# A change to a kernel

A Trainium2 kernel in raw Bass. Each change is traced through the code before it is run; then its result is given, and at the end why.

## The inputs

From the reference program:

~~~python
D_MODEL = 1024
BATCH = 1
SEQ = 512
DEPTH = 1
MEM_LEN = 256
HG_HEADS = 4
HG_KEY_DIM = 128
HG_VAL_DIM = 128
HG_KW = HG_HEADS * HG_KEY_DIM
HG_VW = HG_HEADS * HG_VAL_DIM
HG_CHUNK = 64
ATT_Q_HEADS = 8
ATT_KV_HEADS = 2
ATT_GROUP = ATT_Q_HEADS // ATT_KV_HEADS
ATT_HEAD_DIM = 64
ATT_QW = ATT_Q_HEADS * ATT_HEAD_DIM
ATT_KVW = ATT_KV_HEADS * ATT_HEAD_DIM
WINDOW = 128
ATT_BLOCK = 128
ROPE_THETA = 500000.0
ROT_DIM = ATT_HEAD_DIM // 4
MEM_HEADS = 4
MEM_HEAD_DIM = D_MODEL // MEM_HEADS
D_FF = 2816
CONV_WIDTH = 3
NORM_EPS = 1e-6
IN_SPLITS = (HG_KW, HG_KW, HG_KW, HG_VW, HG_VW, ATT_QW, ATT_KVW, ATT_KVW, D_MODEL, D_MODEL)
IN_COLS = sum(IN_SPLITS)
SPLIT_IDX = [int(c) for c in np.cumsum(IN_SPLITS)[:-1]]
CHUNK = 64
Q_BLOCK = 128
EPS = 1e-6
MLA_HEADS = 8
MLA_NOPE = 64
MLA_ROPE = 32
MLA_V = 64
MLA_Q_RANK = 384
MLA_KV_RANK = 256
ROPE_BASE = 10000.0
MLA_WIDTH = MLA_HEADS * MLA_V
DSA_HEADS = 8
DSA_HEAD_DIM = 64
DSA_WIDTH = DSA_HEADS * DSA_HEAD_DIM
def setup_inputs(seed=0):
    out = dict(first_inputs(seed))
    for name, value in second_inputs(seed + 1).items():
        if name != "x":
            out[name + "_2"] = value
    return out
def setup_inputs(seed=0):
    import zlib
    import numpy as np
    out = dict(_drawn_inputs(seed))
    spreads = {}
    factors = {'norm_mix': 4.625,
     'lower_bounds': 3.299,
     'hg_norm': 6.87,
     'attn_sink': 8.0,
     'norm_mem': 8.0,
     'norm_mem_kv': 8.0,
     'norm_ffn': 3.68,
     'conv_b': 8.0,
     'final_norm': 2.766,
     'norm_g_2': 4.432,
     'g_q_lat_2': 8.0,
     'g_kv_lat_2': 8.0}
    for name, (base, spread) in spreads.items():
        noise = np.random.default_rng([zlib.crc32(name.encode()), seed]).standard_normal(out[name].shape)
        drawn = base * np.exp(spread * noise) if base else spread * noise
        out[name] = __import__('jax').numpy.asarray(drawn.astype(out[name].dtype))
    for name, factor in factors.items():
        out[name] = (out[name] * factor).astype(out[name].dtype)
    return out
~~~

## The kernel

This version passes the check below. Parts that the changes do not touch are left out, as marked.

~~~python
from contextlib import ExitStack
import numpy as np
import concourse.bass as bass
from concourse import mybir
F32, F32R, I32 = mybir.dt.float32, mybir.dt.float32r, mybir.dt.int32
ACT = mybir.ActivationFunctionType
ALU = mybir.AluOpType
AX = mybir.AxisListType
P = 128
S = 512
ST = S // P
D = 1024
DC = D // P
MEM = 256
EPS = 1e-6
# ... lines 16 to 28 left out
ROT_HALF = 8
RUN = 32
# ... lines 31 to 38 left out
IDXW_SCALE = IDX_HEADS ** -0.5
# ... lines 40 to 42 left out
TOEP = 640
# ... lines 44 to 52 left out
RAW_AT, TURN_AT = [0, 1, 3, 5], [2, 4, 6, 7]
MIX = [1, 1, 1, 0] * (DC // 2)
MEM_HEAD = [1, 1, 1, 1, 1, 0, 1, 0]
# ... lines 56 to 63 stand in the diff
    ("q_lat", [1] * 3), ("c_kv", [1] * 2), ("q_idx", [1] * 2), ("small", [1]),
    ("z_a", [1] * 4), ("uq", [1, 0] * 3), ("ukv_k", [1, 0, 0, 0]), ("ukv_v", [1, 0, 0, 0]),
    ("q_b", [1] * 4), ("k_b", [1] * 4), ("v_b", VALUES), ("z_b", [1] * 4),
    ("a_mix", MIX), ("b_mix", MIX), ("out2", [1] * DC),
]
FIRST, ENDS = {}, []
_slots = 0
for _name, _need in STREAM:
    FIRST[_name] = len(ENDS)
# ... lines 73 to 77 left out
def running(table):
    at, n = {}, 0
    for name, count in table:
# ... lines 81 to 88 stand in the diff
                    ("mem_out", DC), ("ffn", DC), ("hidden", FC), ("mix2", DC), ("q_lat", 3),
                    ("c_kv", 2), ("y_a", 4), ("y_b", 4), ("merged2", DC)])
IN_BANKS = {SPLIT[n] + c for n in ("mix", "merged", "memory", "mem", "ffn", "hidden", "mix2", "q_lat", "c_kv", "merged2")
# ... lines 92 to 94 left out
SQUARE, _ = running([(n, CHUNKS[n]) for n in NORMS])
ADDED, _ = running([(n, CHUNKS[n] - 1) for n in NORMS])
TURNED, _ = running([(f"head{h}", 1) for h in range(HG_HEADS)] + [("v_a", 1)] + [(f"mem{h}", 2) for h in range(MEM_HEADS)]
                    + [("v_b", 4)])
SILU, _ = running([("q_r", 4), ("g_r", 4), ("z_a", 4), ("z_b", 4)])
HALF_DONE, _ = running([("rec_mix", DC // 2), ("att_mix", DC // 2), ("uq", 3), ("ukv_k", 3), ("ukv_v", 3),
                        ("a_mix", DC // 2), ("b_mix", DC // 2)])
ROTATE, _ = running([("first", 5), ("second", 3)])
def band(i):
    return max(0, i - 1), min(ST, i + 2)
def causal(i):
    return 0, i + 1
KINDS = {
    "window": dict(heads=[0, 4, 1, 5, 2, 6, 3, 7], keys=band, per_round=8, banks=1, out="att", group=2),
    "memory": dict(heads=list(range(MEM_HEADS)), keys=lambda i: (0, 2), per_round=4, banks=2, out="mem_out", group=1),
    "mla": dict(heads=list(range(8)), keys=causal, per_round=8, banks=1, out="y_a", group=2),
    "dsa": dict(heads=list(range(8)), keys=causal, per_round=8, banks=1, out="y_b", group=2),
# ... lines 112 to 149 left out
VEC, VEC_COLS = running([
    ("norm_mix", 8), ("norm_mem", 8), ("norm_mem_kv", 8), ("norm_ffn", 8), ("final_norm", 8),
# ... lines 152 to 159 stand in the diff
AT_D, COLS_D = running(CONST_D)
def build(nc, stream, xT, memT, pos, vecs, ident_d, const_r, const_a, const_d, sink_d, relb_d, gvec, x1_d, out_d):
    with ExitStack() as ctx:
        def sem(name):
            return ctx.enter_context(nc.semaphore(name))
# ... lines 165 to 169 left out
        def place(name, shape, dt=F32, at=None):
            size = 4 * int(np.prod(shape[1:]))
            off = aligned(size) if at is None else at
            assert off + size <= 229344, (name, off + size)
            if at is None:
# ... lines 175 to 185 left out
        ones = place("ones", [P, P])
# ... lines 187 to 202 left out
        ycol = place("ycol", [P, ST])
# ... lines 204 to 215 left out
        qa = place("qa", [P, 4, S])
        ka = place("ka", [P, S], at=sums0)
        va = place("va", [P, ST, P])
        cosA = place("cosA", [P, S])
        sinA = place("sinA", [P, S])
# ... lines 221 to 248 left out
        wide = place("wide", [P, 2, S], at=sums0)
# ... lines 250 to 305 left out
        qp = place("qp", [P, 2, S])
# ... lines 307 to 311 left out
        kp = place("kp", [P, S])
        ki = place("ki", [P, S])
        pk = place("pk", [P, S], at=rl0)
# ... lines 315 to 323 left out
        mtD = place("mtD", [P, DC, S])
        sgD = place("sgD", [P, 2, S], at=rl0)
# ... lines 326 to 332 stand in the diff
        def bank(b):
            return pair[b // 2][:, S * (b % 2):S * (b % 2) + S]
# ... lines 335 to 341 left out
        def c_a(name, a, b):
            return cA[:, AT_A[name] + a:AT_A[name] + b]
        def c_r(name, a=0, b=P):
            return cR[:, AT_R[name] + a:AT_R[name] + b]
        def c_d(name, a, b):
            return cD[:, AT_D[name] + a:AT_D[name] + b]
        landed = [sem(f"landed{i}") for i in range(RAW)]
        high_done = sem("high_done")
        split_done = sem("split_done")
        multiplied = sem("multiplied")
        freed = [sem("freed0"), sem("freed1")]
        phase = sem("phase")
        ld_vec, ld_a, ld_pos, ld_mem, ld_d, ld_toep, st_gvec, st_out = (
            sem(n) for n in ("ld_vec", "ld_a", "ld_pos", "ld_mem", "ld_d", "ld_toep", "st_gvec", "st_out"))
        scale_out = sem("scale_out")
        ones_set, borders, angles, waves, spreads, widened, tables, lb_diff, lb_exp = (
            sem(n) for n in ("ones_set", "borders", "angles", "waves", "spreads", "widened", "tables", "lb_diff", "lb_exp"))
        ld_late = [sem(f"ld_late{h}") for h in range(4)]
        ld_x = [sem(f"ld_input{i}") for i in range(DC // 2)]
        half_done = sem("half_done")
        ld_r, st_x1, ld_x1 = sem("ld_r"), sem("st_x1"), sem("ld_x1")
        dve_own = sem("dve_own")
        sq_made, sq_added, sum_done, std_made, r_made = (
            sem(n) for n in ("sq_made", "sq_added", "sum_done", "std_made", "r_made"))
        v_turned = sem("v_turned")
        nt_made, nh_made, nl_made = sem("nt_made"), sem("nh_made"), sem("nl_made")
# ... lines 368 to 374 stand in the diff
        rep_done, rep_out, kpz_made = sem("rep_done"), sem("rep_out"), sem("kpz_made")
        sc_done, masked, s_made = sem("sc_done"), sem("masked"), sem("s_made")
        cross_done, cross_out, o_done, o_out = (sem(n) for n in ("cross_done", "cross_out", "o_done", "o_out"))
        o_sq, o_sum, o_std, o_diag, o_wide = (sem(n) for n in ("o_sq", "o_sum", "o_std", "o_diag", "o_wide"))
        conv_made, fsg_made = sem("conv_made"), sem("fsg_made")
        a_sc, a_max, a_neg, a_exp, a_prob, a_turn, a_pt, a_pv = (
            sem("a_" + n) for n in ("sc", "max", "neg", "exp", "prob", "turn", "pt", "pv"))
        t_sc, t_relu, t_acc = sem("t_sc"), sem("t_relu"), sem("t_acc")
        gv_done, gv_out = sem("gv_done"), sem("gv_out")
        gains_made, eps_set, uh_made, ul_made = (sem(n) for n in ("gains_made", "eps_set", "uh_made", "ul_made"))
        def out_of_bank(eng, g):
            eng.wait_ge(freed[g % 2], g // 2 + 1)
# ... lines 387 to 409 left out
        def _(pool):
            pool.memset(ones[:, :], 1.0).then_inc(ones_set, 1)
# ... lines 412 to 430 left out
        def _(pe):
            mm = nc.tensor.matmul
# ... lines 433 to 439 left out
            def norm_sum(name, width=S):
                pe.wait_ge(sq_added, ADDED[name] + CHUNKS[name] - 1)
                if NORMS.index(name):
                    pe.wait_ge(std_made, NORMS.index(name))
                mm(bank(7)[:, :width], ones[:, :], sums[:, :width], start=True, stop=True).then_inc(sum_done, 1)
# ... lines 445 to 449 left out
            def open_bank(g):
                if g >= 2:
                    out_of_bank(pe, g - 2)
                return bank(g % 2)
# ... lines 454 to 474 left out
            def turn_chunk(stage, raw, at, k, tiles=ST):
                out_of_bank(pe, FIRST[stage] + raw)
                out = open_bank(FIRST[stage] + at)
# ... lines 478 to 487 left out
            def halves(stage, first, n_slots, k_n, xs, then=None):
                for s in range(n_slots):
                    g = FIRST[stage] + first(s)
                    r = open_slot()
                    for half in range(2):
                        out = open_bank(g + half)
                        for k in range(k_n):
                            last = three(out, weight(r, k_n * half + k), xs[k], k == 0, k == k_n - 1)
                        if half == 0:
                            last.then_inc(half_done, 1)
# ... lines 498 to 513 stand in the diff
                else:
                    turn_chunk(f"head{h}", 3, 4, TURNED[f"head{h}"])
            def half_step(h, half):
                g = FIRST[f"head{h}"] + 3
                if half == 0:
                    open_bank(g)
                    open_slot()
                r = (n_slot[0] - 1) % SPL
                for k in range(4 * half, 4 * half + 4):
                    last = three(bank(g % 2), weight(r, k), n_parts[k], k == 0, k == DC - 1)
                if half:
                    last.then_inc(multiplied, 1)
            def token_sums(heads, out):
                for n, (h, i) in enumerate((h, i) for h in heads for i in range(ST)):
                    last = mm(out[:, n:n + 1], kk[:, 0, h, P * i:P * i + P], ones[:, 0:1], start=True, stop=True)
                last.then_inc(o_sum, 1)
            def token_scales(heads):
                for h in heads:
                    pe.wait_ge(o_diag, h + 1)
                    mm(bank((5, 6, 7, 4)[h]), ones[:, :], kk[:, 1, h, :], start=True, stop=True).then_inc(o_wide, 1)
            def recurrence(beside):
                def sums_of(out, d, i, m, first=True, last=True):
                    mm(out, lftH[:, d, i, :], m, start=first, stop=False)
# ... lines 537 to 574 left out
                def tile_scores(h, i):
# ... lines 576 to 588 left out
                    mm(pair[3][:, P * LEVELS:], kfb[:, cs], qT[:, h, cs], start=True, stop=True).then_inc(sc_done, 1)
                def cross_scores(h):
# ... lines 591 to 597 left out
                    for j in range(ST):
# ... lines 599 to 601 left out
                        mm(out[:, P * t:P * t + P], e[:, near_k[j]:near_k[j] + P], e[:, near_q[t]:near_q[t] + P], start=True, stop=True)
                        f = 2 if j < 2 else 0
                        at, step = far_q[f]
                        last = mm(out[:, P * f:P * f + 2 * P].rearrange("p (t k) -> p t k", t=2), e[:, far_k[j]:far_k[j] + P],
                                  e[:, at:at + 2 * step].rearrange("p (t k) -> p t k", t=2)[:, :, :P], start=True, stop=True)
                    last.then_inc(cross_done, 1)
                def output(h):
# ... lines 609 to 614 left out
                    for j in range(ST):
                        last = mm(bank(2), vr[:, j, P * h:P * h + P], Sg[:, j, :], start=j == 0, stop=j == ST - 1)
                    last.then_inc(o_done, 1)
                turn_logs(0)
                head_step(1, 0)
                cross_decays(0)
# ... lines 621 to 627 stand in the diff
                beside(0, 0)
                for h in range(HG_HEADS):
# ... lines 630 to 638 left out
                    else:
                        project("g_first", 0, 1, n_parts)
# ... lines 641 to 661 left out
            def attention(name, terms, value, probs, turned, beside=lambda s: None, tail=lambda n: None):
                kind = KINDS[name]
                units, u0, n, group = kind["units"], kind["first"], len(kind["units"]), kind["group"]
# ... lines 665 to 717 left out
            def mix_part(stage, k, branch, i):
                gate, half = k % 4 < 2, k % 4 - 2
# ... lines 720 to 727 left out
                if i == n - 1:
                    last.then_inc(half_done if half == 0 else multiplied, 1)
# ... lines 730 to 732 left out
            def project_part(stage, c, xs, a, b):
                g = FIRST[stage] + c
                if a == 0:
                    open_bank(g)
# ... lines 737 to 751 left out
            def head_beside(h, j):
                if h + 2 < HG_HEADS:
                    head_step(h + 2, j)
                elif h + 2 == HG_HEADS and j < 4:
                    project("q_a", j, 1, n_parts)
# ... lines 757 to 770 stand in the diff
            pe.wait_ge(o_sq, HG_HEADS)
            token_sums([HG_HEADS - 1], bank(4))
            project("g_rest", 1, 1, n_parts)
            token_scales(range(HG_HEADS - 1))
            project("g_rest", 2, 1, n_parts)
# ... lines 776 to 779 left out
            pe.wait_ge(rotated, 5)
            def window_terms(h, i, keys):
                rows = slice(64 * (h // 4), 64 * (h // 4) + 64)
                return [(qa[rows, h % 4, P * i:P * i + P], ka[rows, keys])]
# ... lines 784 to 836 left out
            mm(bank(6), ones[:, :], sums2[:, :], start=True, stop=False)
            mm(bank(6), eps[:, :], sums[:, :], start=False, stop=True).then_inc(sum_done, 1)
            project("q_lat", 1, 2, u_parts)
            project("c_kv", 0, 2, u_parts)
            def relative_bias(a, b):
                rows = slice(0, REL_BUCKETS)
                mm(bank(7)[0:8, :b - a], relb[:, :], c_d("onehot", a, b)[rows, :], start=True, stop=True).then_inc(gv_done, 1)
# ... lines 844 to 847 left out
            project("small", 0, 1, n_parts)
            project("z_a", 0, 1, n_parts)
            out_of_bank(pe, FIRST["small"])
            pe.wait_ge(nl_made, SPLIT["c_kv"] + 2)
            pe.wait_ge(ld_d, 32)
            for i in range(ST):
                cs = slice(P * i, P * i + P)
                last = nc.tensor.transpose(bank(4)[:, cs], pk[:, cs], ident[:, :])
# ... lines 856 to 862 stand in the diff
                if n:
                    pe.wait_ge(t_acc, 4 * n)
                else:
                    pe.wait_ge(rep_out, 3)
                for g in range(4):
                    rows = slice(32 * g, 32 * g + 32)
                    last = mm(bank(2 + g)[:, :w], qi[rows, h4, P * i:P * i + P], ki[rows, :w], start=True, stop=True)
                last.then_inc(t_sc, 1)
            project("z_a", 1, 1, n_parts)
            pe.wait_ge(std_made, NORMS.index("c_kv") + 1)
# ... lines 873 to 876 left out
            relative_bias(S, TOEP)
# ... lines 878 to 882 left out
            halves("uq", lambda s: 2 * s, 3, 3, ql, lambda s: index_scores(3 + s))
            pe.wait_ge(nl_made, SPLIT["c_kv"] + 2)
            r = open_slot()
            for c in range(4):
                out = open_bank(FIRST["ukv_k"] + c)
                for k in range(2):
# ... lines 889 to 896 stand in the diff
                else:
                    project(stage, j, 1, n_parts)
# ... lines 899 to 905 left out
            for i in range(ST):
                out = open_bank(FIRST["ukv_v"] + i)
# ... lines 908 to 914 left out
            def mla_terms(h, i, keys):
                qs = slice(P * i, P * i + P)
                rows = head_rows(h)
                return [(qn[rows, h // 2, qs], kn[rows, h // 2, keys]),
                        (qp[rows, h // 4, qs], kpz[rows, h // 2 % 2, keys])]
# ... lines 920 to 934 left out
            project("out2", 0, DC, parts(mg2H, mg2L, DC), inputs="merged2")
            def turn_out(i, c):
                out = bank(OUT_BANK[i][c // 4])
                pe.wait_ge(gained, c + 1)
# ... lines 939 to 945 stand in the diff
            pe.wait_ge(std_made, NORMS.index("out"))
            pe.wait_ge(sq_added, ADDED["out"] + DC - 2)
# ... lines 948 to 956 left out
            out_of_bank(pe, FIRST["out2"] + DC - 1)
            for i in (2, 3):
                if i == 3:
                    pe.wait_ge(std_made, NORMS.index("out") + 1)
# ... lines 961 to 964 left out
        def _(act):
            A = nc.scalar.activation
# ... lines 967 to 979 left out
            def copy_out(stage, c, dst, cols=None, scale=1.0):
                b, free = product(stage, c)
                A(dst, b if cols is None else cols(b), ACT.Copy, scale=scale).then_inc(free, 1)
            def squares(name, x, ready, width=S, chunks=None):
                for c in range(CHUNKS[name]) if chunks is None else chunks:
# ... lines 985 to 991 left out
                    A(sq[:, a % 2, :width] if c else sums[:, :width], x[:, c, :], ACT.Square).then_inc(sq_made, 1)
            def deviation(name, width=S):
# ... lines 994 to 997 left out
                A(std[:, :width], bank(7)[:, :width], ACT.Sqrt, scale=1.0 / (P * CHUNKS[name]), bias=EPS).then_inc(std_made, 1)
# ... lines 999 to 1012 left out
            def high(name, c, dst, width=S):
                k = SPLIT[name] + c
                act.wait_ge(nt_made, k + 1)
                A(dst, split_at(k, width), ACT.Copy).then_inc(nh_made, 1)
# ... lines 1017 to 1019 left out
            def sigmoids(stage, chunks):
                for c in chunks:
# ... lines 1022 to 1025 left out
                    A(sgb[:, y % 2, :], b, ACT.Sigmoid).then_inc(sg_made, 1)
            def head_out(h, j):
                stage = f"head{h}"
                if j < 2:
                    b, free = product(stage, j)
                    A(kk[:, j, h, :], b, ACT.Sigmoid).then_inc(free, 1)
                elif j == 2:
# ... lines 1033 to 1035 left out
                    A(sgb[:, h % 2, :], b, ACT.Sigmoid).then_inc(sg_made, 1)
# ... lines 1037 to 1040 left out
            def recurrence(beside):
                two = [x[:, :].rearrange("p (b t) -> p b t", b=2) for x in pair]
                def logs(h):
                    act.wait_ge(f_made, h + 1)
                    A(lg[:, :, :], lf[:, :, :], ACT.Ln).then_inc(lf_made, 1)
                def logs_high(h):
                    act.wait_ge(lf_turned, h + 1)
                    A(lftH[:, :, :, :].rearrange("p d t k -> p (d t k)"), pair[1][:, :], ACT.Copy).then_inc(lh_made, 1)
# ... lines 1049 to 1072 left out
                A(trig[:, 1, :], rest[:, 1, :], ACT.Sin, bias=float(np.pi / 2)).then_inc(waves, 1)
# ... lines 1074 to 1076 left out
                act.wait_ge(widened, 2)
                A(sinA[:, :], bank(6), ACT.Copy).then_inc(tables, 1)
# ... lines 1079 to 1082 left out
                for h in range(HG_HEADS):
# ... lines 1084 to 1101 left out
                    if not more:
                        act.wait_ge(o_sum, 1)
                        A(ocol[:, 0:4 * h], bank(3)[:, 0:4 * h], ACT.Sqrt, scale=1.0 / P, bias=EPS).then_inc(o_std, 1)
                    act.wait_ge(o_done, h + 1)
                    A(kk[:, 0, h, :], bank(2), ACT.Square).then_inc(o_sq, 1)
                    A(qT[:, h, :], bank(2), ACT.Copy).then_inc(o_out, 1)
            def last_deviation():
                act.wait_ge(o_sum, 2)
                A(ocol[:, 12:16], bank(4)[:, 0:4], ACT.Sqrt, scale=1.0 / P, bias=EPS).then_inc(o_std, 1)
            def attention(name, probs, turned, dst, sink=False, beside=lambda s: None, tail=lambda n: None):
                kind = KINDS[name]
                units, u0, n, group = kind["units"], kind["first"], len(kind["units"]), kind["group"]
                per, banks = kind["per_round"], kind["banks"]
                turn_lag, _, out_lag = kind["lags"]
                def exponents(x):
# ... lines 1117 to 1123 left out
                    A(px, px, ACT.Exp, bias=st[:, 1:2], accum_out=st[:, 2:3]).then_inc(a_exp, 1)
                def turned_probs(x):
# ... lines 1126 to 1128 left out
                    if i == 0 and j >= 2:
                        act.wait_ge(a_pv, kind["first_head"] + j - j % group - (2 - group))
# ... lines 1131 to 1148 left out
            def mix_out(stage, k, sg, before=None):
                if k % 4 < 2:
# ... lines 1151 to 1157 left out
                    A(sg[:, c % ring, :], bk, ACT.Sigmoid).then_inc(free, 1)
# ... lines 1159 to 1181 left out
            A(lbs[:, 16:32], lbs[:, 16:32], ACT.Exp).then_inc(lb_exp, 1)
# ... lines 1183 to 1198 left out
            for c in range(4):
# ... lines 1200 to 1204 left out
                A(gs[:, c, :], gr[:, c, :], ACT.Sigmoid).then_inc(sg_made, 1)
# ... lines 1206 to 1246 left out
            for j in range(FC):
# ... lines 1248 to 1250 left out
                A(sgb[:, j % 2, :], cv[:, j % 2, :], ACT.Sigmoid).then_inc(fsg_made, 1)
# ... lines 1252 to 1255 left out
            for c in range(DC):
                out_of_bank(act, FIRST["down"] + c)
                A(uH[:, c, :], hT[:, c, :], ACT.Copy, scale=g12[:, c:c + 1]).then_inc(uh_made, 1)
                for n, total in ((0, sums), (1, sums2)):
# ... lines 1260 to 1265 left out
                    A(sq[:, a % 2, :] if c else total[:, :], hT[:, c, :], ACT.Square,
                      scale=vcol("final_norm", c) if n else 1.0).then_inc(sq_made, 1)
# ... lines 1268 to 1270 left out
            A(std[:, :], bank(6), ACT.Sqrt, scale=1.0 / D, bias=EPS * EPS).then_inc(std_made, 1)
            act.wait_ge(r_made, NORMS.index("final") + 1)
            A(bank(2), sums2[:, :], ACT.Copy).then_inc(scale_out, 1)
            A(std[:, :], bank(7), ACT.Sqrt, scale=1.0 / D, bias=EPS).then_inc(std_made, 1)
# ... lines 1275 to 1286 left out
            A(wtok[:, :, :], bank(4).rearrange("p (t k) -> p t k", k=P)[:, :, 64:64 + IDX_HEADS], ACT.Copy,
              scale=IDXW_SCALE).then_inc(rep_out, 1)
            for n, (b, dst) in enumerate(((2, ki), (3, kp))):
                act.wait_ge(rep_done, 2 + n)
                A(dst[:, :], bank(b), ACT.Copy).then_inc(rep_out, 1)
            def index_relu(n):
                w = P * (n // 2 + 2)
                act.wait_ge(t_sc, n + 1)
                for half in range(2):
                    two = pair[1 + half][:, :].rearrange("p (b t) -> p b t", b=2)[:, :, :w]
                    A(two, two, ACT.Relu, scale=IDX_SCALE).then_inc(t_relu, 1)
            sigmoids("z_a", [1])
            act.wait_ge(gv_done, 1)
            A(gv[:, :S], bank(7)[0:8, :], ACT.Copy).then_inc(gv_out, 1)
# ... lines 1301 to 1303 left out
            A(gv[:, S:], bank(7)[0:8, :TOEP - S], ACT.Copy).then_inc(gv_out, 1)
# ... lines 1305 to 1320 left out
            act.dma_start(gvec, gv[:, None, :].broadcast_to([8, P, TOEP])).then_inc(st_gvec, 16)
# ... lines 1322 to 1334 left out
            def load_bias(h, done):
                act.dma_start(toep[:, h % 4, :], bass.AP(gvec.tensor, h * P * TOEP + P - 1, [[TOEP - 1, P], [1, S]])).then_inc(done, 16)
# ... lines 1337 to 1347 left out
            barrier()
            act.dma_start(hT[:, :, :], x1_d).then_inc(ld_x1, 16)
# ... lines 1350 to 1356 stand in the diff
                A(yo[:, i, S:], bank(OUT_BANK[i][1]), ACT.Copy, scale=ycol[:, i:i + 1]).then_inc(y_right, 1)
        @block.vector
        def _(dve):
# ... lines 1360 to 1369 left out
            def product(stage, c):
                g = FIRST[stage] + c
                dve.wait_ge(multiplied, ENDS[g])
                return bank(g % 2), freed[g % 2]
# ... lines 1374 to 1394 left out
            def inverse(name, width=S):
                i = NORMS.index(name)
                dve.wait_ge(std_made, i + 1)
# ... lines 1398 to 1410 left out
            def silu(stage, chunks, dst, scale=None):
                for c in chunks:
# ... lines 1413 to 1415 left out
                    if scale is None:
                        V.tensor_tensor(dst[:, c, :], b, sg, ALU.mult).then_inc(free, 1)
# ... lines 1418 to 1434 stand in the diff
                    b, free = product(stage, c)
                    V.tensor_tensor(hT[:, c, :], b, hT[:, c, :], ALU.add).then_inc(free, 1)
# ... lines 1437 to 1458 left out
            def recurrence():
# ... lines 1460 to 1539 left out
                def start(h):
                    keys(h)
                    out_of_bank(dve, FIRST[f"head{h}"] + 2)
# ... lines 1543 to 1548 left out
                logs_low(0)
                spread_waves()
                start(0)
# ... lines 1552 to 1558 stand in the diff
                        dve.wait_ge(tables, 2)
                        for c in (0, 1):
                            out_of_bank(dve, FIRST[f"head{2 + c}"] + 2)
# ... lines 1562 to 1575 left out
                    if h + 2 < HG_HEADS:
                        queries(h + 2)
                    select(h, 3)
# ... lines 1579 to 1585 stand in the diff
                own(V.reciprocal(ocol[:, cols], ocol[:, cols]))
                for h in heads:
                    for i in range(ST):
# ... lines 1589 to 1603 left out
            def rotary_angles():
                pi = float(np.float32(3.1415925))
# ... lines 1606 to 1612 left out
                src = ang[:, None, :].broadcast_to([P, 2, RUN])
                for piece in (PI_A, PI_B, PI_C):
                    own(V.scalar_tensor_tensor(out=rest[:, :, :], in0=turn[:, :, :], scalar=-piece, in1=src,
                                               op0=ALU.mult, op1=ALU.add))
                    src = rest[:, :, :]
# ... lines 1618 to 1620 left out
            def spread_waves():
                dve.wait_ge(waves, 1)
                dve.wait_ge(ld_a, 48)
                for n in range(2):
                    V.tensor_tensor(wide[:, n, :].rearrange("p (c j) -> p c j", j=RUN),
                                    trig[:, n, None, :].broadcast_to([P, S // RUN, RUN]),
                                    c_a("spread", 0, S).rearrange("p (c j) -> p c j", j=RUN), ALU.mult).then_inc(spreads, 1)
            def cosines():
                dve.wait_ge(widened, 2)
                V.tensor_scalar(cosA[:, :], bank(7), vcol("still", 0), None, ALU.add).then_inc(tables, 1)
            def attention(name, x_buf, scale, mask, hi, lo, bias=None, sink=False, gate=None,
                          beside=lambda s: None, tail=lambda n: None):
                kind = KINDS[name]
                units, u0, n, group = kind["units"], kind["first"], len(kind["units"]), kind["group"]
                per, banks = kind["per_round"], kind["banks"]
                out_lag = kind["lags"][2]
                def row_max(x):
# ... lines 1638 to 1643 left out
                    sx, src, by = x_buf[:, u % 4, :w], bank(2 + u % 2)[:, :w], scale
                    if bias is not None:
                        own(V.scalar_tensor_tensor(out=sx, in0=src, scalar=scale, in1=bias(h, i),
                                                   op0=ALU.mult, op1=ALU.add))
                        src, by = sx, 1.0
# ... lines 1649 to 1667 left out
                for s in range(steps + out_lag + 3):
# ... lines 1669 to 1678 left out
                    if 0 <= y < n and y % per == per - 1:
                        rnd = y // per
                        for bk in range(banks):
# ... lines 1682 to 1684 left out
                            src = bank(6 + (rnd % 2 if banks == 1 else bk))
                            if gate is None:
                                V.tensor_copy(out, src).then_inc(nt_made, 1)
                            else:
                                V.tensor_tensor(out, src, gate[:, c, :], ALU.mult).then_inc(nt_made, 1)
# ... lines 1690 to 1702 left out
            def first_branch(stage, c, sg, mt):
                mix_branch(stage, c, sg, lambda c, src, g, free:
                           V.tensor_tensor(mt[:, c, :], src, g, ALU.mult).then_inc(free, 1))
            def merge(stage, sg, mt, name, hi, lo, beside=lambda p: None):
                def use(c, src, g, free):
                    out = open_split(name, c)
                    V.tensor_tensor(bank(2 + c % 2), src, g, ALU.mult).then_inc(free, 1)
# ... lines 1710 to 1807 left out
            V.memset(eps[:, :], EPS).then_inc(eps_set, 1)
# ... lines 1809 to 1823 left out
            dve.wait_ge(std_made, NORMS.index("final") + 1)
# ... lines 1825 to 1847 left out
            inverse("c_kv")
            norm("c_kv", ckv, "g_kv_lat_2", ckH, ckL)
# ... lines 1850 to 1856 stand in the diff
            silu("z_a", [1], za)
            at = {1: 0, 2: 2 * P, 3: 5 * P}
# ... lines 1859 to 1864 left out
            def index_sum(n):
# ... lines 1866 to 1868 left out
                for k in range(4):
# ... lines 1870 to 1873 left out
                    V.scalar_tensor_tensor(out=acc, in0=bank(2 + k)[:, :w], scalar=wtok[:, i, h:h + 1],
                                           in1=acc if h else c_d("causal", S - w, S),
# ... lines 1876 to 1891 left out
                    top_keys(1, r)
                index_sum(n)
# ... lines 1894 to 1900 stand in the diff
            barrier()
            def causal_mask(i):
                return c_d("causal", S - P * (i + 1), S)
# ... lines 1904 to 1936 left out
            dve.wait_ge(std_made, NORMS.index("out") + 1)
            V.reciprocal(ycol[:, :], ycol[:, :]).then_inc(r_made, 1)
            dve.wait_ge(r_made, NORMS.index("out") + 1)
            for i in range(ST):
                dve.wait_ge(y_turned, i + 1)
                V.tensor_scalar(yo[:, i, :S], bank(OUT_BANK[i][0]), ycol[:, i:i + 1], None, ALU.mult).then_inc(y_left, 1)
def level_constants():
    out = {n: np.zeros((P, LQ), np.float32) for n in ("Df", "Db")}
    masks = np.zeros((P, 8, P), np.float32)
    u = np.arange(P)
# ... lines 1947 to 1962 left out
    s, t = u[:, None], u[None, :]
    out["Pf"], out["Uf"] = s <= t, s > t
# ... lines 1965 to 1980 stand in the diff
    k, t = np.arange(P)[:, None], np.arange(S)[None, :]
    c["spread"] = t // RUN == k % (S // RUN)
    c["pick"] = np.zeros((P, P))
# ... lines 1984 to 1995 stand in the diff
    nb, exact = REL_BUCKETS // 2, REL_BUCKETS // 4
    n = np.abs(rel)
    far = np.log(np.maximum(n, 1).astype(np.float32) / np.float32(exact)) / np.log(REL_MAX / exact) * (nb - exact)
    far = np.minimum(exact + far.astype(np.float32).astype(np.int32), nb - 1)
    bucket = (rel > 0) * nb + np.where(n < exact, n, far)
    onehot = np.zeros((P, TOEP), np.float32)
    onehot[bucket, np.arange(TOEP)] = 1.0
# ... lines 2003 to 2009 stand in the diff
    k, n = w.shape
    x = w.reshape(k // P, P, n // P, P).transpose(2, 1, 0, 3).reshape(n // P, P, k)
    if pad_to is not None:
        x = np.concatenate([x, np.zeros((n // P, P, pad_to - k), w.dtype)], 2)
    return x
def wide(w):
    return np.concatenate([w, np.zeros((w.shape[0], P - w.shape[1]), w.dtype)], 1)
def weight_stream(a):
    SLOT = BLK * P
    def per_slot(x, count):
        n, p, k = x.shape
        x = x.reshape(n // count, count, p, k).transpose(0, 2, 1, 3).reshape(n // count, p, count * k)
        return np.concatenate([x, np.zeros((n // count, p, SLOT - count * k), x.dtype)], 2)
# ... lines 2023 to 2029 left out
    q_r, fz_f, fz_b, i_r, g_r, q_a, k_a, v_a, gate_r, gate_a = np.split(w, cuts, 1)
    q_a = q_a.reshape(D, 2, 4, 64).transpose(0, 2, 1, 3).reshape(D, 512)
# ... lines 2032 to 2037 left out
    uq = a["w_uq_2"][0].reshape(384, 8, 96)
    uq = np.concatenate([uq[:, :, :64].reshape(384, 512), uq[:, [0, 2, 1, 3, 4, 6, 5, 7], 64:].reshape(384, 256)], 1)
# ... lines 2040 to 2078 left out
    named.update(conv_w=conv, lower=lower, inv_freq=inv, still=still)
    return np.concatenate([named[n] for n in VEC], 1)
# ... lines 2081 to 2103 left out
~~~

## The check

Each version is built for the chip and then run in the instruction-level simulator with its race detector on. The run must end, and the outputs must be finite and agree with the reference within bounds. A version can fail by a data race, a semaphore race, a deadlock, NaN or inf, wrong values, a read of memory that it has not written, or a refusal by the build. The simulator fills memory that was never written with NaN and refuses most reads of bytes that still belong to an earlier tile.

## Change 1, to the kernel above

~~~diff
--- before.py
+++ after.py
@@ -56,8 +56,7 @@
 HEAD = [1, 1, 1, 1, 0]
 STREAM = [
     ("head0", HEAD), ("head1", HEAD), ("head2", HEAD), ("head3", HEAD), ("q_a", [1] * 4),
-    ("q_turn", [0] * 2), ("k_a", [1]), ("q_turn2", [0] * 2), ("g_first", [1]), ("v_a", [1, 0]),
-    ("k_turn", [0]), ("g_rest", [1] * 3),
+    ("k_a", [1]), ("g_first", [1]), ("v_a", [1, 0]), ("g_rest", [1] * 3),
     ("rec_mix", MIX), ("att_mix", MIX), ("mix_out", [1] * DC),
     ("mem0", MEM_HEAD), ("mem1", MEM_HEAD), ("mem2", MEM_HEAD), ("mem3", MEM_HEAD), ("mem_o", [1] * DC),
     ("up", [1] * (2 * FC)), ("down", [3] * DC),
@@ -81,8 +80,6 @@
         at[name] = n
         n += count
     return at, n
-def q_turn(c):
-    return FIRST["q_turn"] + c if c < 2 else FIRST["q_turn2"] + c - 2
 def g_r(c):
     return FIRST["g_rest"] + c - 1 if c else FIRST["g_first"]
 SPLIT, _ = running([("mix", DC), ("rec", 4), ("att", 4), ("merged", DC), ("memory", DC), ("mem", DC),
@@ -152,8 +149,8 @@
     ("norm_g_2", 8), ("final_g_2", 8), ("g_q_lat_2", 3), ("g_kv_lat_2", 2), ("hg_norm", 4),
     ("conv_w", 3 * FC), ("conv_b", FC), ("lower", 16), ("inv_freq", 1), ("still", 1)])
 CONST_R = [("Df", LQ), ("Db", LQ), ("Pf", P), ("Uf", P), ("Pb", P), ("Ub", P), ("all", P)]
-CONST_A = [("level", 8 * P), ("perm", P), ("band", 3 * P), ("spread", S), ("pick", P)]
-CONST_D = [("perm", P), ("cos", S), ("sin", S), ("causal", S), ("onehot", TOEP), ("rep_k", P), ("rep_r", P), ("rep_p", P),
+CONST_A = [("level", 8 * P), ("signed", P), ("band", 3 * P), ("spread", S), ("pick", P)]
+CONST_D = [("cos", S), ("sin", S), ("causal", S), ("onehot", TOEP), ("rep_k", P), ("rep_r", P),
            ("parity", 2)]
 AT_R, COLS_R = running(CONST_R)
 AT_A, COLS_A = running(CONST_A)
@@ -326,7 +323,8 @@
         assert top[0] <= b0
         mg2L = place("mg2L", [P, DC, S], F32R, at=b0)
         mg2H = place("mg2H", [P, DC, S], F32R, at=late0 + 4 * 8 * S)
-        OUT_BANK = [(2, 3), (4, 5), (6, 1), (7, 0)]
+        last_bank = (FIRST["out2"] + DC - 1) % 2
+        OUT_BANK = [(2, 3), (4, 5), (6, last_bank), (7, 1 - last_bank)]
         ga = place("ga", [P, DC, S], at=nH0)
         yo = place("yo", [P, ST, D], at=nH0 + 4 * DC * S)
         pair = [ctx.enter_context(nc.psum_tensor(f"pair{i}", [P, 2 * S], F32)) for i in range(4)]
@@ -368,7 +366,7 @@
         sg_made = sem("sg_made")
         x1_made, gained, y_turned = sem("x1_made"), sem("gained"), sem("y_turned")
         y_left, y_right = sem("y_left"), sem("y_right")
-        rot_done, rot_used, rotated = sem("rot_done"), sem("rot_used"), sem("rotated")
+        swapped, part_made, rotated = sem("swapped"), sem("part_made"), sem("rotated")
         f_made, lf_made, lf_turned, lh_made, lft_made, zero_one = (
             sem(n) for n in ("f_made", "lf_made", "lf_turned", "lh_made", "lft_made", "zero_one"))
         dec_done, exp_done, x_made, k_made = (sem(n) for n in ("dec_done", "exp_done", "x_made", "k_made"))
@@ -498,16 +496,6 @@
                     last.then_inc(multiplied, 1)
                     if then is not None:
                         then(s)
-            def rotate(name, n, src, raw, perm, at=None, to=None):
-                m = ROTATE[name] + n
-                out_of_bank(pe, raw)
-                if at is not None:
-                    out = open_bank(at)
-                else:
-                    if n >= 2:
-                        pe.wait_ge(rot_used, n - 1)
-                    out = bank(4 + m % 2 if to is None else to)
-                mm(out, perm, src, start=True, stop=True).then_inc(rot_done, 1)
             def head_step(h, j):
                 if j < 4:
                     project(f"head{h}", j, 1, n_parts, inputs="mix" if h + j == 0 else None)
@@ -621,7 +609,7 @@
                 head_step(1, 1)
                 for n in range(2):
                     pe.wait_ge(spreads, n + 1)
-                    mm(bank(6 + n), c_a("pick", 0, P), wide[:, n, :], start=True, stop=True).then_inc(widened, 1)
+                    mm(bank(6 + n), c_a(("signed", "pick")[n], 0, P), wide[:, n, :], start=True, stop=True).then_inc(widened, 1)
                 tile_decays(0, 0)
                 for j in range(2, 5):
                     head_step(1, j)
@@ -757,14 +745,10 @@
                 elif h + 1 == HG_HEADS:
                     if j == 1:
                         project("k_a", 0, 1, n_parts)
-                    if j < 2:
-                        for c in (2 * j, 2 * j + 1):
-                            rotate("first", c, qa[:, c, :], FIRST["q_a"] + c, c_a("perm", 0, P), q_turn(c))
                     elif j == 2:
                         project("v_a", 0, 1, n_parts)
                     elif j == 3:
                         turn_chunk("v_a", 0, 1, TURNED["v_a"])
-                        rotate("first", 4, ka[:, :], FIRST["k_a"], c_a("perm", 0, P), FIRST["k_turn"])
                     elif j == 4:
                         project("g_rest", 0, 1, n_parts)
             recurrence(head_beside)
@@ -856,7 +840,6 @@
             last.then_inc(rep_done, 1)
             mm(bank(2), c_d("rep_k", 0, P), pk[:, :], start=True, stop=True).then_inc(rep_done, 1)
             mm(bank(3), c_d("rep_r", 0, P), pk[:, :], start=True, stop=True).then_inc(rep_done, 1)
-            rotate("second", 0, pk[:, :], FIRST["small"], c_d("rep_p", 0, P), to=6)
             def index_scores(n):
                 i, h4 = n // 2 + 1, n % 2
                 w = P * (i + 1)
@@ -889,8 +872,6 @@
                     last = three(out, weight(r, 2 * c + k), ck[k], k == 0, k == 1)
                 last.then_inc(half_done if c < 3 else multiplied, 1)
             pe.wait_ge(t_acc, 3 * IDX_HEADS)
-            for c in range(2):
-                rotate("second", 1 + c, qp[:, c, :], FIRST["uq"] + 4 + c, c_d("perm", 0, P))
             def dsa_product(stage, j):
                 if stage == "v_b":
                     values(stage, j)
@@ -939,7 +920,7 @@
                 return nc.tensor.transpose(out[:, P * (c % 4):P * (c % 4) + P], ga[:, c, P * i:P * i + P], ident[:, :])
             def token_squares(x, start, stop):
                 for i in range(ST):
-                    last = mm(bank(0)[:, i:i + 1], x[:, P * i:P * i + P], ones[:, 0:1],
+                    last = mm(bank(1 - last_bank)[:, i:i + 1], x[:, P * i:P * i + P], ones[:, 0:1],
                               start=start and i == 0, stop=stop and i == ST - 1)
                 return last
             out_of_bank(pe, FIRST["out2"] + DC - 2)
@@ -1350,7 +1331,7 @@
             merge("b_mix", sgD, mg2H, "merged2", "a_mix")
             squares("out", hT, residual("out2"))
             act.wait_ge(sum_done, NORMS.index("out") + 1)
-            A(ycol[:, :], bank(0)[:, :ST], ACT.Sqrt, scale=1.0 / D, bias=EPS).then_inc(std_made, 1)
+            A(ycol[:, :], bank(1 - last_bank)[:, :ST], ACT.Sqrt, scale=1.0 / D, bias=EPS).then_inc(std_made, 1)
             act.wait_ge(r_made, NORMS.index("out") + 1)
             for i in range(ST):
                 act.wait_ge(y_turned, i + 1)
@@ -1418,17 +1399,17 @@
                     else:
                         V.scalar_tensor_tensor(out=dst[:, c, :], in0=b, scalar=scale, in1=sg,
                                                op0=ALU.mult, op1=ALU.mult).then_inc(free, 1)
-            def rotate(name, n, x, cos, sin, at=None, to=None):
+            def rotate(name, n, x, cos, sin, half, group):
                 m = ROTATE[name] + n
-                dve.wait_ge(rot_done, m + 1)
+                swap = [i + half if i % group < half else i - half if i % group < 2 * half else i for i in range(32)]
                 if m:
                     dve.wait_ge(rotated, m)
-                partners, read = (bank(4 + m % 2 if to is None else to), rot_used) if at is None else (bank(at % 2), freed[at % 2])
                 part = (sq if name == "second" else sgb)[:, m % 2, :]
-                V.tensor_tensor(part, partners, sin, ALU.mult).then_inc(read, 1)
+                V.stream_shuffle(part, x, swap).then_inc(swapped, 1)
+                dve.wait_ge(swapped, m + 1)
+                V.tensor_tensor(part, part, sin, ALU.mult).then_inc(part_made, 1)
                 own(V.tensor_tensor(x, x, cos, ALU.mult))
-                if at is not None:
-                    out_of_bank(dve, at)
+                dve.wait_ge(part_made, m + 1)
                 V.tensor_tensor(x, x, part, ALU.add).then_inc(rotated, 1)
             def residual(stage, name, chunks=range(DC), after=lambda c: None):
                 for c in chunks:
@@ -1552,7 +1533,8 @@
                 cosines()
                 queries(1)
                 def turn_queries(c):
-                    rotate("first", c, qa[:, c, :], cosA[:, :], sinA[:, :], q_turn(c))
+                    out_of_bank(dve, FIRST["q_a"] + c)
+                    rotate("first", c, qa[:, c, :], cosA[:, :], sinA[:, :], ROT_HALF, 32)
                 for h in range(HG_HEADS):
                     more = h + 1 < HG_HEADS
                     if not more:
@@ -1579,7 +1561,8 @@
                     if more:
                         start(h + 1)
                     else:
-                        rotate("first", 4, ka[:, :], cosA[:, :], sinA[:, :], FIRST["k_turn"])
+                        out_of_bank(dve, FIRST["k_a"])
+                        rotate("first", 4, ka[:, :], cosA[:, :], sinA[:, :], ROT_HALF, 32)
             def token_diagonals(n, heads):
                 dve.wait_ge(o_std, n)
                 cols = slice(4 * heads[0], 4 * heads[-1] + 4)
@@ -1850,7 +1833,7 @@
             silu("z_a", [0], za)
             dve.wait_ge(ld_d, 32)
             dve.wait_ge(rep_out, 3)
-            rotate("second", 0, kp[:, :], c_d("cos", 0, S), c_d("sin", 0, S), to=6)
+            rotate("second", 0, kp[:, :], c_d("cos", 0, S), c_d("sin", 0, S), 16, 32)
             dve.wait_ge(rotated, ROTATE["second"] + 1)
             for g in range(2):
                 V.tensor_scalar(kpz[:, g, :], kp[:, :], c_d("parity", g, g + 1), None, ALU.mult).then_inc(kpz_made, 1)
@@ -1894,7 +1877,8 @@
             for r in range(6, 10):
                 top_keys(1, r)
             for c in range(2):
-                rotate("second", 1 + c, qp[:, c, :], c_d("cos", 0, S), c_d("sin", 0, S))
+                out_of_bank(dve, FIRST["uq"] + 4 + c)
+                rotate("second", 1 + c, qp[:, c, :], c_d("cos", 0, S), c_d("sin", 0, S), 16, 32)
             for r in range(10, TOPK // 8):
                 top_keys(1, r)
             dve.wait_ge(t_acc, 3 * IDX_HEADS)
@@ -1965,16 +1949,8 @@
     out["Pb"], out["Ub"] = s >= t, s < t
     out["level"] = masks.reshape(P, -1)
     return out
-def rotary_partners(group, half):
-    m = np.zeros((P, P), np.float32)
-    for g in range(0, P, group):
-        for r in range(half):
-            m[g + half + r, g + r] = -1.0
-            m[g + r, g + half + r] = 1.0
-    return m
 def constants_a():
     c = level_constants()
-    c["perm"] = rotary_partners(64, ROT_HALF)
     q, k = np.arange(P)[:, None], np.arange(3 * P)[None, :] - P
     c["band"] = np.where(np.abs(q - k) <= 128, 0.0, NEG)
     c["all"] = np.ones((P, P))
@@ -1984,12 +1960,14 @@
     for g in (0, 64):
         for r in range(2 * ROT_HALF):
             c["pick"][P // ROT_HALF * (r % ROT_HALF):P // ROT_HALF * (r % ROT_HALF + 1), g + r] = 1.0
+    c["signed"] = c["pick"] * np.where(np.arange(P) % 64 < ROT_HALF, -1.0, 1.0)
     return [np.concatenate([np.asarray(c[n], np.float32) for n, _ in table], 1) for table in (CONST_R, CONST_A)]
 def constants_d():
-    c = {"perm": rotary_partners(32, 16)}
+    c = {}
     freqs = np.float32(10000.0) ** (-np.arange(16, dtype=np.float32) / np.float32(16))
     angle = np.arange(S, dtype=np.float32)[None, :] * freqs[np.arange(P) % 16][:, None]
-    c["cos"], c["sin"] = np.cos(angle), np.sin(angle)
+    c["cos"] = np.cos(angle)
+    c["sin"] = np.sin(angle) * np.where(np.arange(P) % 32 < 16, -1.0, 1.0)[:, None]
     q, k = np.arange(P)[:, None], np.arange(S)[None, :] - (S - P)
     c["causal"] = np.where((k < 0) | (k // 64 <= q // 64), 0.0, NEG)
     rel = np.arange(TOEP) - (S - 1)
@@ -2003,7 +1981,6 @@
     c["onehot"] = onehot
     c["rep_k"] = np.arange(P)[:, None] == np.arange(P)[None, :] % 32
     c["rep_r"] = np.arange(P)[:, None] == 32 + np.arange(P)[None, :] % 32
-    c["rep_p"] = np.roll(c["perm"] * (np.arange(P)[:, None] < 32), 32, 0)[:, np.arange(P) % 32]
     c["parity"] = np.arange(P)[:, None] // 32 % 2 == np.arange(2)[None, :]
     return np.concatenate([np.asarray(c[n], np.float32) for n, _ in CONST_D], 1)
 def blocks(w, pad_to=None):
~~~

### Trace

1. Hunks in order.
 - STREAM drops q_turn (2), q_turn2 (2) and k_turn (1). All five are zero-weight entries. The `q_turn` helper goes.
 - CONST_A swaps `perm` for `signed`, both 128 columns. CONST_D drops `perm` and `rep_p`.
 - OUT_BANK is computed from `last_bank`.
 - Semaphores `rot_done` and `rot_used` become `swapped` and `part_made`.
 - PE `rotate` and all its calls go. The `widened` matmul n=0 takes `signed`.
 - `token_squares` and the ACT Sqrt for ycol move to `bank(1 - last_bank)`.
 - DVE `rotate` uses `stream_shuffle`. Its callers gain `out_of_bank` waits on q_a, k_a and uq.
 - The host tables change: signed sin, and `rotary_partners` removed.

2. Order of the stream on PE. In `head_beside` with h=3, j=1 projects k_a, j=2 projects v_a, j=3 turns v_a, and j=4 projects g_rest 0. The old table placed k_a after two turns and g_first between the last turns and v_a, so g_first comes between j=1 and j=2. The new table k_a, g_first, v_a, g_rest keeps that order. The remaining `elif j == 2` now hangs on `if j == 1`; j=0 matches nothing, as intended. The dropped entries had count 0, so the weight slots do not shift.

3. Parities. Slots per stage: four heads give 20, q_a reaches 24, k_a 25, g_first 26, v_a 28, g_rest 31. It was 36 before, with k_turn included. The shift is five, so every later stage flips banks 0 and 1. Does printed code fix a bank 0 or 1 after that point? `open_bank` returns `bank(g % 2)`, `product` the same, and `halves` uses `open_bank(g + half)`. Index scores use banks 2 to 5, norm sums 6 and 7, merge `2 + c % 2`. The fixed uses are OUT_BANK and the token squares, and both are rewritten.

4. The out2 end in numbers. Before, OUT_BANK held (6,1),(7,0), so the last chunk was on bank 1. An odd shift puts it on bank 0: `last_bank` = 0, OUT_BANK = (2,3),(4,5),(6,0),(7,1), squares on bank 1. The squares follow `out_of_bank(pe, FIRST["out2"] + DC - 2)`, whose bank is 1 now. Tile i=2 takes bank 0 after `out_of_bank(... DC - 1)`. Tile i=3 takes bank 1 after `std_made` reaches the Sqrt that read it. ACT reads the same `1 - last_bank`. The roles match the old ones with the banks exchanged.

5. Arithmetic of the first rotation. The old matrix gave out[g+r] = -x[g+8+r] and out[g+8+r] = x[g+r], with g in steps of 64. The new list has 0..7 → 8..15, 8..15 → 0..7, and 16..31 to themselves. It repeats in each 32 partitions, so partitions 32 to 47 are also swapped. Does that spoil head rows 32..47? `pick` fills only columns g to g+15 for g = 0 and 64, so sinA is zero there and the product adds a finite zero. cosA there is only the `still` column, as before. `signed` multiplies along columns, which are the output partitions of the matmul, so rows 0..7 of each 64 get -sin. n=0 is the sine (n=1 carries the pi/2 bias) and bank 6 goes to sinA. The numbers agree.

6. Second rotation. half=16 swaps 0..15 with 16..31 in each 32. sin is negated where p%32 < 16. The old `perm` with group 32 gave the same sign. For kp, `rep_p` produced the partners of the rows replicated by `rep_r`; shuffling kp itself gives them directly. The swap is its own inverse, so the direction of the list does not matter.

7. Hazards inside `rotate`. The shuffle reads x and writes part, then `wait_ge(swapped, m + 1)` precedes the multiply that reads part and the in-place `x*cos`. The Trainium skill's Vector engine page says same-engine order alone does not make a read-after-write safe; here the wait is present. The final add reads part after `wait_ge(part_made, m + 1)`, and x after `own(...)`, whose body is left out but which serves the same dependence in `rotary_angles`. Counts run m = 0..3, 4, then 5, 6, 7. Each semaphore rises by one per call on DVE alone, so no other increment can meet a wait. Reuse of `part` slot m%2 needs the add of m-2 finished; `wait_ge(rotated, m)` covers m-1 too.

8. Waits that went with `rot_done`. qa[:, c] used to be ordered through PE's `out_of_bank(pe, raw)`. DVE now has `out_of_bank(dve, FIRST["q_a"] + c)`. For c=0, g=20: freed[0] ≥ 11; for c=3, g=23: freed[1] ≥ 12. Increments of one parity are sequential because PE opens g only after g-2 is free, so the value names the copy. ka has g=24: freed[0] ≥ 13. qp waits on uq+4 and uq+5, kp on `rep_out` 3. PE no longer reads qa, ka or qp for partners, so in-place writes need no extra guard.

9. Other users of the scratch. sgb was last shared with the q_r sigmoids; DVE waits for head2 and head3 slot 2 to be freed, near `tables` 2, before turning queries. The g_r sigmoids go to `gs`. sq for m=5 is written after `inverse("c_kv")`, which waits for the deviation made from the finished sums; later printed squares come after the barrier. No overlap is found.

10. Deadlock. Could DVE wait for uq+5 while PE needs later DVE work? The uq halves call `index_scores(3 + s)` up to n=5, needing t_acc 20 from `index_sum(4)`, which DVE issues before round 6 of `top_keys`. The old wait required PE past `t_acc` 24 as well, so the new one is weaker. For q_a and k_a the new waits also ask for less than the old turns did.

11. Readers of `rotated`: PE waits 5 before the window, DVE waits ROTATE["second"] + 1 = 6 before kpz. Counts unchanged. The constant `signed` is in memory, since `spreads` follows DVE's `wait_ge(ld_a, 48)`.

12. Legality of the shuffle: SBUF to SBUF, 128 partitions, a 32-entry list, fp32. The skill's Vector page lists STREAM_SHUFFLE at 1x for fp32, with a 32-way permute. The builder's own argument checks are not visible. Two-input multiplies start all operands at partition 0.

13. Weighing. No fault follows from the printed lines. The riskiest new accesses are the shuffle of qa, closed by `out_of_bank(dve, FIRST["q_a"] + c)` and `wait_ge(swapped, m + 1)`, and the flipped banks at the output, closed by `last_bank`. The residue is an unseen fixed bank in omitted lines or a builder rule on the shuffle. The forecast is a pass.

Verdict before the run: it passes the check (chance of passing: 90 in 100).

### Result

The version passed the check. It also gave the right result on a Trainium2 chip.

## Why change 1 passed

A near version failed with a data race:

~~~text
PsumBankConflict: PSUM bank conflict (core 0): DVE READ(pair0) and the earlier PE WRITE(pair0) both use PSUM bank 0, partitions 0-31, and nothing orders them: the earlier instruction is PE instruction #6380 and engine DVE is only synchronized with PE instructions through #6377.
Prior Instruction I-7747 :  PE Matmult out=[dt.float32@pair0_set+2:[[1024, 128], [1, 1]]] in=[dt.float32@ones_56_set:[[128, 128], [1, 1]], dt.float32@sums_59_set+256:[[512, 128], [1, 128]]] start_tensor_calc=False stop_tensor_calc=False tile_size=(128, 128) tile_position=(0, 0) 
[cut]
~~~

From that version to this one:

~~~diff
--- before.py
+++ after.py
@@ -324,5 +324,6 @@
         mg2L = place("mg2L", [P, DC, S], F32R, at=b0)
         mg2H = place("mg2H", [P, DC, S], F32R, at=late0 + 4 * 8 * S)
-        OUT_BANK = [(2, 3), (4, 5), (6, 1), (7, 0)]
+        last_bank = (FIRST["out2"] + DC - 1) % 2
+        OUT_BANK = [(2, 3), (4, 5), (6, last_bank), (7, 1 - last_bank)]
         ga = place("ga", [P, DC, S], at=nH0)
         yo = place("yo", [P, ST, D], at=nH0 + 4 * DC * S)
@@ -920,5 +921,5 @@
             def token_squares(x, start, stop):
                 for i in range(ST):
-                    last = mm(bank(0)[:, i:i + 1], x[:, P * i:P * i + P], ones[:, 0:1],
+                    last = mm(bank(1 - last_bank)[:, i:i + 1], x[:, P * i:P * i + P], ones[:, 0:1],
                               start=start and i == 0, stop=stop and i == ST - 1)
                 return last
@@ -1331,5 +1332,5 @@
             squares("out", hT, residual("out2"))
             act.wait_ge(sum_done, NORMS.index("out") + 1)
-            A(ycol[:, :], bank(0)[:, :ST], ACT.Sqrt, scale=1.0 / D, bias=EPS).then_inc(std_made, 1)
+            A(ycol[:, :], bank(1 - last_bank)[:, :ST], ACT.Sqrt, scale=1.0 / D, bias=EPS).then_inc(std_made, 1)
             act.wait_ge(r_made, NORMS.index("out") + 1)
             for i in range(ST):
~~~

The change drops five zero-weight entries from `STREAM`, an odd number, so every later `g % 2` flips. The last chunk of `out2` moves from bank 1 to bank 0, and chunk `DC - 2` to bank 1. That is the easiest place to break, because the first `token_squares` call waits for `out_of_bank(pe, FIRST["out2"] + DC - 2)` and not for that of the last chunk, while DVE may still be reading the last chunk. `bank(1 - last_bank)` puts the squares on bank 1, the bank that wait freed. The ACT `Sqrt` reads the same bank, and `OUT_BANK` gives tile 2 `last_bank` and tile 3 the other.

The near version kept `bank(0)`. Its message names PE #6380, a matmul of `sums` by one column of `ones` into `pair0_set+2`, which is the `i = 2` product of `token_squares`. DVE reads bank 0 while synchronized only through #6377. The DVE instruction is not named; likely it is the `out2` add of the last chunk, whose wait on `multiplied` ends before these products. In the old kernel that chunk was on bank 1, so the fixed bank 0 was safe.

The rule comes from the message and the PSUM page: two engines on one bank and quadrant need an order, whatever the columns.

The shuffle is held by `dve.wait_ge(swapped, m + 1)` and `dve.wait_ge(part_made, m + 1)`.

The trace in hindsight. The forecast was right. Steps 3 and 4 decided it: 36 minus 31 is five, so parity flips, and the squares belong on bank 1 behind the `DC - 2` wait. Recounted: `freed` 11, 12 and 13 for g = 20, 23 and 24; `rotated` 5 and 6; `t_acc` 20 and 24. Step 3's search for other fixed uses of banks 0 and 1, step 7's reading of `own`, and step 9's sharing of `sgb` and `sq` rested partly on left-out lines. The pass settles the doubt in step 12 about the builder accepting this `stream_shuffle`, and finds no unseen fixed bank at fault. The chip's right result is a separate run in favour.

To carry over. When a change removes entries from a table whose running index picks a bank by parity, count the removed entries ahead of each literal bank number's use and, if odd, check that bank number against the wait that frees that bank.
